# A change to a kernel

A Trainium2 kernel in Tile. Each change is traced through the code before it is run; then its result is given, and at the end why.

## The inputs

From the reference program:

~~~python
D_MODEL = 1024
BATCH = 1
SEQ = 512
DEPTH = 1
HEAD_DIM = D_MODEL // 16
RET_HEADS = 8
NSA_HEADS = 8
NSA_KV_GROUPS = 2
HEADS_PER_GROUP = NSA_HEADS // NSA_KV_GROUPS
RET_WIDTH = RET_HEADS * HEAD_DIM
NSA_WIDTH = NSA_HEADS * HEAD_DIM
MIX_WIDTH = RET_WIDTH + NSA_WIDTH
KV_WIDTH = NSA_KV_GROUPS * HEAD_DIM
RET_CHUNK = 128
RET_ROPE_BASE = 10000.0
NSA_ROPE_BASE = 500000.0
ROPE_DIM = HEAD_DIM // 4
CMP_BLOCK = 32
CMP_STRIDE = 16
CMP_HIDDEN = 256
SLC_BLOCK = 64
SLC_TOPK = 16
WINDOW = 512
NSA_QBLK = 64
NEG = -1e30
BIG = 1e9
EPS = 1e-6
SPLITS = (RET_WIDTH, RET_WIDTH, RET_WIDTH, RET_WIDTH, NSA_WIDTH, 6 * KV_WIDTH, 3 * NSA_HEADS, NSA_WIDTH)
PROJ_WIDTH = sum(SPLITS)
CHUNK = 64
HEAD_DIM_2 = 64
H_SB = 8
H_CH = 8
W_SB = H_SB * HEAD_DIM_2
W_CH = H_CH * HEAD_DIM_2
MIX_WIDTH_2 = W_SB + W_CH
LOOKBACK = 8
BAND = (LOOKBACK + 1) * CHUNK
REL_CLIP = 128
Q_BLOCK = 128
D_FF = 2816
PLE_DIM = 256
NEG_INF = -1e30
_drawn_inputs = setup_inputs
def setup_inputs(seed=0):
    out = dict(first_inputs(seed))
    for name, value in second_inputs(seed + 1).items():
        if name != "x":
            out[name + "_2"] = value
    return out
def setup_inputs(seed=0):
    import zlib
    import numpy as np
    out = dict(_drawn_inputs(seed))
    spreads = {}
    factors = {'g_post': 2.729,
     'cmp_pe_k': 8.0,
     'cmp_w1_k': 2.773,
     'cmp_w2_k': 2.838,
     'cmp_pe_v': 4.865,
     'rel_bias_2': 8.0,
     'g_ffn2_pre_2': 2.855,
     'g_ffn2_post_2': 4.161}
    for name, (base, spread) in spreads.items():
        noise = np.random.default_rng([zlib.crc32(name.encode()), seed]).standard_normal(out[name].shape)
        drawn = base * np.exp(spread * noise) if base else spread * noise
        out[name] = __import__('jax').numpy.asarray(drawn.astype(out[name].dtype))
    for name, factor in factors.items():
        out[name] = (out[name] * factor).astype(out[name].dtype)
    return out
~~~

## The kernel

This version passes the check below. Parts that the changes do not touch are left out, as marked.

~~~python
import math
from contextlib import ExitStack
import numpy as np
import concourse.bass as bass
import concourse.tile as tile
from concourse import mybir
from concourse.bass_utils import run_bass_kernel_spmd as _run
F32 = mybir.dt.float32
F32R = mybir.dt.float32r
I32 = mybir.dt.int32
AF = mybir.ActivationFunctionType
ALU = mybir.AluOpType
AX = mybir.AxisListType
PSUM = bass.MemoryType.PSUM
P = 128
SEQ = 512
D = 1024
NT = SEQ // P
HD = 64
D_FF = 2816
# ... lines 21 to 29 stand in the diff
    if a.shape[1] < 1024:
        a = np.concatenate([a, np.zeros((P, 1024 - a.shape[1]), np.float32)], axis=1)
    return a
def _nsa_perm():
    return np.concatenate([np.arange(h * HD, (h + 1) * HD) for p in range(4) for h in (p, p + 4)])
def weight_items():
    items = []
    def tm(name, src, cols, nks, rows=None):
        k0 = 0
        for i, nk in enumerate(nks):
            def f(inp, k0=k0, nk=nk):
                w = inp[src][0]
                if rows is not None:
                    w = w[rows]
                return _tm(w, cols, k0, nk)
            items.append(((name, i), f))
            k0 += nk
    r = np.arange
    two = [2] * 4
    perm = _nsa_perm()
    for part in (1, 0):
        for h in range(2):
            c0 = part * D + h * 512
# ... lines 53 to 62 stand in the diff
                w = inp[s][0][i * 512:(i + 1) * 512]
                return w.reshape(4, P, 256).transpose(1, 0, 2).reshape(P, 1024)
            items.append((("w1" + which, i), f))
    def f2(inp):
        a = np.stack([inp["cmp_w2_" + s][0].reshape(2, P, HD) for s in "kv"])
# ... lines 68 to 73 stand in the diff
    for i in range(4):
        tm(("rg", i), "w_in", r(1536 + i * P, 1536 + (i + 1) * P), [8])
    for i in range(4):
        tm(("ng", i), "w_in", 3352 + perm[i * P:(i + 1) * P], [8])
    out_rows = np.concatenate([np.arange(512), 512 + perm])
# ... lines 79 to 109 left out
def const_tables():
    a = np.zeros((P, C1_W), np.float32)
# ... lines 112 to 118 stand in the diff
    gq = np.exp(t[:, None] * lg[None, :]) * HD ** -0.5
    gk = np.exp(-t[:, None] * lg[None, :])
    a[:, 896:928] = gq.reshape(NT, P, 8).transpose(1, 0, 2).reshape(P, 32)
# ... lines 122 to 128 stand in the diff
    a[:, 1128] = (i >= 31)
    a[:, 1129] = -0.5
    b = np.zeros((P, C2_W), np.float32)
# ... lines 132 to 138 stand in the diff
    f = lambda s: np.asarray(inp[s])
    host = {k: np.asarray(v) for k, v in inp.items()}
    out = {"wpack": np.stack([fn(host) for _, fn in ITEMS])}
    out["x"] = f("x")[0]
    out["ct"] = np.ascontiguousarray(f("c")[0].reshape(8, P).T)
# ... lines 144 to 155 left out
    rb = f("rel_bias_2")[0]
# ... lines 157 to 164 left out
class Prog:
    def __init__(self, ctx, nc, tc, a, out, dbg=None, stop=None):
        self.nc, self.tc, self.a, self.out = nc, tc, a, out
        self.dbg = dbg or {}
        self.stop = stop
        self.sb = ctx.enter_context(tc.tile_pool(name="sb", bufs=1))
        self.ps = ctx.enter_context(tc.tile_pool(name="ps", bufs=8, space=PSUM))
        self.dr = ctx.enter_context(tc.tile_pool(name="dr", bufs=1, space=bass.MemoryType.DRAM))
        self.n = 0
        self.dma_at = 0
        self.split_at = 0
        self.get_at = 0
        self.raw = {}
        self.hl = {}
        self.RA, self.SA = 6, 2
    def name(self, s):
        self.n += 1
        return f"{s}_{self.n}"
    def U(self, shape, dt=F32, s="u"):
        return self.sb.tile(shape, dt, name=self.name(s), tag="u", bufs=N_UNITS)
    def S(self, shape, dt=F32, s="s"):
        return self.sb.tile(shape, dt, name=self.name(s), tag="s", bufs=N_SMALL)
    def T(self, shape, dt=F32, s="t", bufs=12):
        return self.sb.tile(shape, dt, name=self.name(s), tag="t", bufs=bufs)
# ... lines 189 to 195 stand in the diff
            t = self.U([P, 1024], F32, "raw")
            self.nc.sync.dma_start(t, self.a["wpack"][self.dma_at])
            self.raw[self.dma_at] = t
            self.dma_at += 1
# ... lines 200 to 221 left out
    def mm3(self, out, ah, al, bh, bl, start, stop):
        mm = self.nc.tensor.matmul
        mm(out, ah, bh, start=start, stop=False)
        mm(out, ah, bl, start=False, stop=False)
        mm(out, al, bh, start=False, stop=stop)
    def tm_group(self, name, nks, lhs, banks, ncols=512, tail=0, done=None):
        toks = list(range(len(banks)))
        nk_all = sum(nks)
        k = 0
        def one(it, kk, kg, t):
            h, l = it
            ah, al = lhs(kg, t)
            c = slice(kk * ncols, (kk + 1) * ncols)
            self.mm3(banks[t][:, :ncols], ah, al, h[:, c], l[:, c], kg == 0, kg == nk_all - 1)
        n = len(nks)
        for i in range(n - tail):
            it = self.get((name, i))
            for kk in range(nks[i]):
                for t in toks:
                    one(it, kk, k + kk, t)
                    yield
            k += nks[i]
        if tail:
            its = [self.get((name, i)) for i in range(n - tail, n)]
            for t in toks:
                kg = k
                for it, nk in zip(its, nks[n - tail:]):
                    for kk in range(nk):
                        one(it, kk, kg, t)
                        kg += 1
                        yield
                if done:
                    done(t)
        elif done:
            for t in toks:
                done(t)
    def fm_tile(self, name, xh, xl, bank, c0=0, c1=512, it=None):
# ... lines 259 to 261 left out
        mm = self.nc.tensor.matmul
# ... lines 263 to 269 left out
    def bank_transpose(self, src, xh, xl, t):
        nc = self.nc
        for q in range(2):
            b = self.B("tp")
            for j in range(4):
                k = 4 * q + j
                nc.tensor.transpose(b[:, j * P:(j + 1) * P], src[:, k * P:(k + 1) * P], self.ident)
            for u in range(2):
                hv = xh[2 * q + u][:, :, t * P:(t + 1) * P]
                lv = xl[2 * q + u][:, :, t * P:(t + 1) * P]
                bv = b[:, u * 256:(u + 1) * 256].rearrange("p (k c) -> p k c", k=2)
                nc.scalar.activation(hv, bv, AF.Copy)
                nc.vector.tensor_tensor(lv, bv, hv.bitcast(F32), op=ALU.subtract)
    def new_x(self):
        return ([self.U([P, 2, 512], F32R, "xh") for _ in range(4)], [self.U([P, 2, 512], F32R, "xl") for _ in range(4)])
    def row(self, s, off=0):
        t = self.U([P, 1024], F32, "row")
        src = self.a[s]
        self.nc.gpsimd.dma_start(t, bass.AP(tensor=src.tensor, offset=src.offset + off, ap=[[0, P], [1, 1024]]))
        return t
    def rstd(self, ss, n, eps=EPS):
        r = self.T([P, 1])
        self.nc.gpsimd.tensor_scalar(r, ss, 1.0 / n, eps, op0=ALU.mult, op1=ALU.add)
        r2 = self.T([P, 1])
        self.nc.gpsimd.tensor_tensor(r2, r, self.nh, op=ALU.pow)
        return r2
# ... lines 296 to 300 left out
        b.ss = self.T([P, NT, 4], F32, "ss")
        b.fg, b.x, b.xn, b.r = {}, {}, {}, {}
        b.xh = b.xl = None
        return b
    def post_half(self, b, t, h, bank, gate=None):
# ... lines 306 to 309 left out
        junk = self.S([P, 512], F32, "junk")
        nc.scalar.activation(junk, src, AF.Square, accum_out=b.ss[:, t, h:h + 1])
        nc.vector.tensor_tensor(b.fg[t][:, h * 512:(h + 1) * 512], src, b.grow[:, h * 512:(h + 1) * 512], op=ALU.mult)
    def post_stage(self, b, t, stage):
# ... lines 314 to 318 left out
        elif stage == 2:
# ... lines 320 to 328 left out
            junk = b.fg[t]
# ... lines 330 to 350 left out
    def load_x(self, b):
        for t in range(NT):
            b.x[t] = self.U([P, 1024], F32, "xres")
            self.nc.gpsimd.dma_start(b.x[t], b.xsrc(t))
# ... lines 355 to 362 left out
        for _ in group(done):
# ... lines 364 to 370 left out
def run_all(g):
    for _ in g:
        pass
def weave(main, fill, ratio=1.0):
    acc = 0.0
    for n in main:
        acc += ratio * (1 if n is None else n)
        while acc >= 1.0:
            acc -= 1.0
            next(fill, None)
def chain(*gs):
    for g in gs:
        yield from g
def bview(ap, shape):
    return ap.to_broadcast(shape)
class Part1(Prog):
    def load_consts(self):
# ... lines 388 to 395 stand in the diff
        o = C1[key] - P
        return self.k1[:, o:o + w]
    def rope_tables(self):
        nc = self.nc
        pi = self.C([P, 5], I32, "pos")
# ... lines 401 to 444 left out
    def modulation(self, part, cb, epilogue):
        for h in range(2):
            b = self.B("ada")
            yield from self.tm_group(("ada", part, h), [2] * 4, lambda k, t: (self.ch[:, k, :], self.cl[:, k, :]), [b])
            epilogue(h, b)
# ... lines 450 to 462 stand in the diff
        self.ch = self.U([P, 8, P], F32R, "ch")
        self.cl = self.U([P, 8, P], F32R, "cl")
# ... lines 465 to 499 stand in the diff
            hv = dh[u][:, :, t * P:(t + 1) * P]
            lv = dl[u][:, :, t * P:(t + 1) * P]
            bv = b[:, u * 256:(u + 1) * 256].rearrange("p (k c) -> p k c", k=2)
            nc.scalar.activation(hv, bv, AF.Copy)
            nc.vector.tensor_tensor(lv, bv, hv.bitcast(F32), op=ALU.subtract)
    def rot_ret(self, bank, dec, t):
        nc = self.nc
        qs = self.S([P, 8, 2, 32], F32, "qs")
# ... lines 508 to 512 left out
        cs, sn = self.cosd[:, t], self.sind[:, t]
# ... lines 514 to 521 left out
    def rot16(self, qs, n, t, rows=P):
# ... lines 523 to 525 left out
        cs = self.cos16[:rows, t].rearrange("p a c -> p (a c)")
# ... lines 527 to 532 left out
    def two(self, s):
        return [self.U([P, 2, 512], F32R, s) for _ in range(2)]
    def proj_ret(self):
        nc = self.nc
        self.qh, self.ql, self.kh, self.kl = (self.two(s) for s in ("qh", "ql", "kh", "kl"))
        self.rv = [self.U([P, 8, 128], F32R, "rv") for _ in range(NT)]
        decq, deck = self.k1s("decq", 32), self.k1s("deck", 32)
        def rot(banks, dec, dh, dl):
            for t in range(NT):
                r = self.rot_ret(banks[t], dec, t)
                yield
                self.tr4(r, dh, dl, t)
                yield
        def vout(banks):
            for t in range(NT):
# ... lines 548 to 550 left out
                nc.vector.tensor_scalar(m, m, 1.0 / 64, None, op0=ALU.mult)
                vs = self.S([P, 8, 64], F32, "vs")
                nc.vector.tensor_tensor(vs, v3, m[:, :, None].to_broadcast([P, 8, 64]), op=ALU.subtract)
                nc.scalar.activation(self.rv[t][:, :, 0:64], vs, AF.Copy)
                nc.vector.tensor_tensor(self.rv[t][:, :, 64:128], vs, self.rv[t][:, :, 0:64].bitcast(F32), op=ALU.subtract)
# ... lines 556 to 567 stand in the diff
        self.nqh, self.nql = self.two("nqh"), self.two("nql")
        b = [self.B("nq") for _ in range(NT)]
        yield from self.tm_group("nq", [2] * 4, self.lhs_x, b)
# ... lines 571 to 577 stand in the diff
            nq_out(t)
            yield
        self.kTh = self.U([P, 2, 512], F32R, "kTh")
        self.kTl = self.U([P, 2, 512], F32R, "kTl")
        self.vsw = [self.U([P, 2, 2, 2, 128], F32R, "vsw") for _ in range(2)]
        b = [self.B("kvsw") for _ in range(NT)]
        yield from self.tm_group("kvsw", [2] * 4, self.lhs_x, b)
        for t in range(NT):
            v = b[t].rearrange("p (s kv c) -> p s kv c", s=2, kv=2)
            ks = self.S([P, 4, 64], F32, "ks")
            nc.scalar.activation(ks.rearrange("p (s g) c -> p s (g c)", s=2), v[:, :, 0, :], AF.Copy)
            vv = v[:, :, 1, :].rearrange("p s (g c) -> p s g c", g=2)
            vh = self.vsw[t // 2][:, t % 2, :, :, 0:64]
            nc.scalar.activation(vh, vv, AF.Copy)
            nc.vector.tensor_tensor(self.vsw[t // 2][:, t % 2, :, :, 64:128], vv, vh.bitcast(F32), op=ALU.subtract)
# ... lines 593 to 598 stand in the diff
        self.gl = self.C([P, NT, 24], F32, "gl")
        for t in range(NT):
# ... lines 601 to 607 stand in the diff
                for par in range(2):
                    src = tp[g * 64:(g + 1) * 64, 0:256].rearrange("p (kv m two) -> p kv m two", kv=2, two=2)[:, :, :, par]
                    dst = self.K2[par * 64:(par + 1) * 64, :, g, t * 64:(t + 1) * 64]
                    if par == 0:
                        nc.scalar.activation(dst, src, AF.Copy)
# ... lines 613 to 615 left out
    def compress(self):
# ... lines 617 to 620 left out
        for kv in range(2):
# ... lines 622 to 628 left out
            for u in range(2):
                v = Ff[:, u * 8:(u + 1) * 8].rearrange("p m g n -> p m (g n)")
                nc.scalar.activation(fs[u][:, :, 0, :], v, AF.Copy)
                nc.vector.tensor_tensor(fs[u][:, :, 1, :], v, fs[u][:, :, 0, :].bitcast(F32), op=ALU.subtract)
            FS.append(fs)
# ... lines 634 to 640 stand in the diff
                    m = i * 4 + m4
# ... lines 642 to 649 left out
            tmp = self.S([P, 256], F32, "hf")
            hs = self.S([P, 256], F32, "hs")
# ... lines 652 to 663 stand in the diff
            hid.append((hh, hl))
            yield
# ... lines 666 to 672 stand in the diff
                c = slice(kv * 128 + j * 64, kv * 128 + (j + 1) * 64)
                sel = (lambda z: z[:, j].rearrange("p r n -> p (r n)")[:, 0:M])
                self.mm3(b[0:M, 0:64], sel(hh), sel(hl), wh[:, c], wl[:, c], j == 0, j == 1)
            outs.append(b)
# ... lines 677 to 683 stand in the diff
        nc.gpsimd.memset(self.bdh.bitcast(F32), 0.0)
        nc.gpsimd.memset(self.bdl.bitcast(F32), 0.0)
        for g in range(2):
            r, c = slice(g * 64, g * 64 + 64), slice(g * 32, g * 32 + 32)
            nc.scalar.activation(self.bdh[r, c], tp[0:64, c], AF.Copy)
# ... lines 689 to 693 left out
    def blocks(self, pt):
        H, L, Z = pt
        yield 0, H[:, 0:512], L[:, 0:512]
        yield 1, H[:, 512:896], L[:, 512:896]
# ... lines 698 to 704 stand in the diff
        h, l = {"X": (H[:, 0:512], L[:, 0:512]), "Y": (H[:, 512:1024], L[:, 512:1024]), "Z": (Z[:, 0, :], Z[:, 1, :])}[piece]
        nc.scalar.activation(h, src, AF.Copy)
        nc.vector.tensor_tensor(l, src, h.bitcast(F32), op=ALU.subtract)
    def av(self, bank, pt, v, start, stop):
        for jb, h, l in self.blocks(pt):
# ... lines 710 to 718 left out
    def qk_t(self, bank, c0, jb, qh, ql, kh, kl, rows, first=True):
# ... lines 720 to 722 left out
        mm = self.nc.tensor.matmul
        skip = not first
        mm(o, kh[rows, kc], qh[rows, q], start=first, stop=False, skip_group_check=skip)
        mm(o, kh[rows, kc], ql[rows, q], start=False, stop=False, skip_group_check=skip)
# ... lines 727 to 733 stand in the diff
            if len(srcs) > 1:
                if i == 0:
                    acc = sq
                else:
                    nc.vector.tensor_tensor(acc, acc, sq, op=ALU.add)
# ... lines 739 to 744 left out
        nc.vector.tensor_scalar(vf, b[:, 0:NT * n], 1.0 / count, eps, op0=ALU.mult, op1=ALU.add)
# ... lines 746 to 752 stand in the diff
                                   v.rearrange("p t n -> p (t n)")[:, :, None].to_broadcast([P, NT * n, w]))
# ... lines 754 to 756 left out
    def retention(self):
# ... lines 758 to 760 left out
        self.o_ret = [self.U([P, 2, 512], F32, "oret") for _ in range(2)]
        pts = {}
        banks = {}
        def scores(h, piece):
# ... lines 765 to 771 stand in the diff
                d = b.rearrange("p (a c) -> p a c", a=4)[:, 0:4:3, :]
                nc.vector.tensor_tensor(d, d, rmask[:, None, :].to_broadcast([P, 2, P]), op=ALU.mult)
                self.pt_split(pts[h], "Y", b)
            else:
                jb = 0 if piece == "X" else 2
                self.qk_t(b, 0, jb, qh, ql, kh, kl, r)
# ... lines 778 to 784 stand in the diff
        rs = {}
        def norm_a(p):
            rs[p] = self.feature_rstd([self.o_ret[p // 2][:, p % 2]], ones64[:, 0:P:64], 2, HD, 1e-5)
# ... lines 788 to 811 left out
    def sm_scores(self, st, it, qh, ql, kh, kl, rows, add):
# ... lines 813 to 819 stand in the diff
        mm(b[:, :n], ql[rows, q], kh[rows, 0:n], start=False, stop=True)
        pr = self.S([P, 512], F32, "pr")
        m = st["m"]
        i0, i1 = b[:, :n], add(it)
        o = pr[:, :n]
        if len(i1.shape) == 3:
# ... lines 826 to 834 stand in the diff
        m, pr, n = st["m"], st["p"][it], (it + 1) * P
        nc.vector.reciprocal(m[:, it, 3:4], m[:, it, 2:3])
        if gate is None:
            nc.vector.tensor_scalar(pr[:, :n], pr[:, :n], m[:, it, 3:4], None, op0=ALU.mult)
        else:
            nc.vector.tensor_scalar(pr[:, :n], pr[:, :n], m[:, it, 3:4], gate(it), op0=ALU.mult, op1=ALU.mult)
    def sm_trans(self, st, piece):
# ... lines 842 to 848 stand in the diff
            bl = [(1, 1), (1, 2), (1, 3), (3, 3)]
        else:
            bl = [(2, 2), (2, 3)]
        for n, (jb, it) in enumerate(bl):
# ... lines 853 to 875 left out
    def cmp_attention(self):
        nc = self.nc
        e = self.S([P, NT * 24], F32, "ge")
        glf = self.gl.rearrange("p t c -> p (t c)")
        nc.scalar.activation(e, glf, AF.Exp, scale=-1.0)
        nc.vector.tensor_scalar(e, e, 1.0, None, op0=ALU.add)
        nc.vector.reciprocal(glf, e)
# ... lines 883 to 891 stand in the diff
                         self.bdh, self.bdl, True, True)
            s = self.S([P, 8, 32], F32, "cs")
            cm = self.k1s("cmask", 128)[:, t * 32:(t + 1) * 32]
# ... lines 895 to 903 stand in the diff
            gv = gates[:, t, :, 0].rearrange("p (g q) -> p q g", g=2)
            nc.vector.tensor_tensor(mv, mv, gv, op=ALU.mult)
            if t == 0:
                nc.vector.tensor_scalar(m[:, :, 2], m[:, :, 2], vis, None, op0=ALU.mult)
            nc.vector.tensor_tensor(s, s, m[:, :, 2:3].to_broadcast([P, 8, 32]), op=ALU.mult)
            sf = s.rearrange("p h n -> p (h n)")
            for u in range(2):
                nc.tensor.transpose(tps[u][:, t * P:(t + 1) * P], sf[:, u * P:(u + 1) * P], self.ident)
            yield
        self.pch = self.U([P, 2, 512], F32R, "pch")
        self.pcl = self.U([P, 2, 512], F32R, "pcl")
        for u in range(2):
            nc.scalar.activation(self.pch[:, u], tps[u], AF.Copy)
            nc.vector.tensor_tensor(self.pcl[:, u], tps[u], self.pch[:, u].bitcast(F32), op=ALU.subtract)
        yield
    def nsa(self):
        nc = self.nc
        self.o_nsa = [self.U([P, 2, 512], F32, "onsa") for _ in range(2)]
        cm = self.k1s("cm", 512)
        banks = {}
        units = []
        for p in range(4):
            for g in range(2):
                rows = slice(g * 64, g * 64 + 64)
# ... lines 928 to 934 stand in the diff
                            nc.tensor.matmul(b, self.vcr[r, :], src[r, p // 2, :], start=i == 0, stop=False)
                    def finish(st, p=p, g=g, s=s):
                        b = banks[p, g]
                        self.av(b, st["pt"], lambda jb: self.vsw[jb // 2][:, jb % 2, s, g, :], False, s == 1)
                        if s == 1:
                            self.fixup(b, self.o_nsa[p // 2][:, p % 2], g)
                    u = dict(qk=(self.nqh[p // 2][:, p % 2], self.nql[p // 2][:, p % 2], self.kTh[:, s], self.kTl[:, s]),
                             rows=rows, add=lambda it: cm[:, 512 - (it + 1) * P:512],
                             gate=lambda it, head=head, s=s: self.gates[:, it, head, 1 + s:2 + s], finish=finish)
                    if s == 0:
                        u["begin"] = begin
                    units.append(u)
        yield from self.sm_pipeline(units)
# ... lines 948 to 956 left out
        it = self.get((("rg", i), 0) if i < 4 else (("ng", i - 4), 0))
        yield from self.fm_tile(None, self.xh, self.xl, b, it=it)
# ... lines 959 to 969 left out
        self.xh, self.xl = self.new_x()
# ... lines 971 to 978 left out
    def out_proj(self, name, n, grow, xsrc, nxt, tail=3, lhs=None):
        b = self.post_begin(grow, xsrc, nxt)
        self.load_x(b)
        banks = [self.B("o0") for _ in range(NT)]
# ... lines 983 to 989 stand in the diff
    def part1(self):
        self.xs = [self.dr.tile([P, 1024], F32, name=f"xs{t}") for t in range(NT)]
        self.startup()
# ... lines 993 to 1007 stand in the diff
# ... lines 1008 to 1010 left out
        grow2 = self.row("g_ffn1_pre_2")
        self.out_proj("wo", 4, self.gpost, lambda t: self.a["x"][t * P:(t + 1) * P, :], dict(save=True, grow=grow2))
class Part2(Part1):
# ... lines 1014 to 1059 left out
    def qk2(self, nm, scale, dh, dl, half_n=False):
        nc = self.nc
        def out(i, b):
            h, l = dh[i // 2][:, i % 2], dl[i // 2][:, i % 2]
            nc.scalar.activation(h, b, AF.Copy, scale=scale)
            nc.vector.scalar_tensor_tensor(l, b, scale, h.bitcast(F32), op0=ALU.mult, op1=ALU.subtract)
        if half_n:
            its = [self.get(((nm, i), 0)) for i in range(4)]
            bs = [self.B(nm) for _ in range(4)]
            for c0 in (0, 256):
                for it, b in zip(its, bs):
                    yield from self.fm_tile(None, self.xh, self.xl, b, c0, c0 + 256, it=it)
            for i in range(4):
                out(i, bs[i])
        else:
            for i in range(4):
                it = self.get(((nm, i), 0))
                b = self.B(nm)
                yield from self.fm_tile(None, self.xh, self.xl, b, it=it)
                out(i, b)
# ... lines 1080 to 1087 left out
    def stick(self):
        nc = self.nc
        mm = nc.tensor.matmul
# ... lines 1091 to 1094 left out
        def zs(h):
            p, r = h // 2, slice(64 * (h % 2), 64 * (h % 2) + 64)
            qh, ql = self.qah[p // 2][:, p % 2], self.qal[p // 2][:, p % 2]
            kh, kl = self.kah[p // 2][:, p % 2], self.kal[p // 2][:, p % 2]
            s = st[h] = {"b": {}, "sp": {}}
            T = self.U([P, 1024], F32, "st")
            TZ = self.S([P, 256], F32, "stz")
            s["t"] = {"X": T[:, 0:512], "Y": T[:, 512:1024], "Z": TZ}
            H, L, Z = self.new_pt()
# ... lines 1104 to 1110 stand in the diff
                    mm(b[:, c0:c0 + P], idr, sneg, start=False, stop=True, skip_group_check=True)
                w = 256 if piece == "Z" else 512
                t = s["t"][piece]
# ... lines 1114 to 1124 left out
        def acc(h):
            s = st[h]
            s["pt"] = self.new_pt()
            for piece in "YZX":
# ... lines 1129 to 1138 left out
                w = 256 if piece == "Z" else 512
                t = s["t"][piece]
                nc.scalar.activation(t, b[:, :w], AF.Exp)
                self.pt_split(s["pt"], piece, t)
# ... lines 1143 to 1149 stand in the diff
        for h in range(9):
            gs = []
            if h < 8:
                gs.append(zs(h))
# ... lines 1154 to 1162 left out
    def band(self):
        nc = self.nc
        self.o_b = [self.U([P, 2, 512], F32, "ob") for _ in range(2)]
        rbf = self.C([P, 8], F32, "rbf")
        nc.gpsimd.dma_start(rbf, self.a["rbf"])
        rb = [self.U([P, 4, 256], F32, "rb") for _ in range(2)]
        bm = self.k2[:, 384:512]
# ... lines 1170 to 1172 left out
        for h in range(8):
            p, rows = h // 2, slice(64 * (h % 2), 64 * (h % 2) + 64)
            bias = {}
# ... lines 1176 to 1187 stand in the diff
                                  self.kbh[p // 2][:, p % 2], self.kbl[p // 2][:, p % 2]),
                              rows=rows, add=lambda it, bias=bias: bias["t"][:, 512 - (it + 1) * P:512],
                              gate=None, begin=begin, finish=finish))
        yield from self.sm_pipeline(units)
# ... lines 1192 to 1201 left out
    def ple(self):
        nc = self.nc
        pt = self.U([P, 2, 512], F32, "pt")
# ... lines 1205 to 1221 left out
        banks = [self.B("pg") for _ in range(NT)]
# ... lines 1223 to 1225 left out
        banks1 = [self.B("pg") for _ in range(NT)]
# ... lines 1227 to 1231 left out
    def part2(self):
# ... lines 1233 to 1238 left out
        run_all(self.qk2("qa", HD ** -0.5, self.qah, self.qal, half_n=True))
        run_all(self.qk2("ka", 1.0, self.kah, self.kal))
        self.va = [self.U([P, 8, 128], F32R, "va") for _ in range(NT)]
        run_all(self.v2("va", self.va))
# ... lines 1243 to 1255 stand in the diff
        gc = self.C([P, 8], F32, "gc")
        nc.gpsimd.dma_start(gc, self.a["gout"])
        mh, ml = self.new_x()
# ... lines 1259 to 1261 left out
        self.xh, self.xl = mh, ml
        if self.stop == "mixed2":
            return
        grow = self.row("g_mix_post_2")
        self.out_proj("wo2", 4, grow, lambda t: self.xs[t], dict(save=True, grow=self.row("g_ffn2_pre_2")))
        self.ffn(2, dict(save=True, grow=None))
        self.ple()
# ... lines 1269 to 1275 stand in the diff
            p.part2()
        if dump:
            dump(p)
def kernel(**inputs):
# ... lines 1280 to 1282 left out
    for name, v in layout(inputs).items():
# ... lines 1284 to 1290 stand in the diff
~~~

## The check

Each version is built for the chip and then run in the instruction-level simulator with its race detector on. The run must end, and the outputs must be finite and agree with the reference within bounds. A version can fail by a data race, a semaphore race, a deadlock, NaN or inf, wrong values, a read of memory that it has not written, or a refusal by the build. The simulator fills memory that was never written with NaN and refuses most reads of bytes that still belong to an earlier tile. Tile gives a tile its slot at its first write; tiles of one tag take their slots in the order in which the code first writes them, while other ready work may be reordered; a deadlock over slots is found when the kernel is built. The race detector takes semaphore waits and drains, with what follows from them, as order. Queue order serves between TensorE's matmuls and transposes, except in the row-tile case below; on another engine it does not order a compute instruction's write after an earlier compute instruction's read, whatever the distance. It also counts as data races, when nothing orders them, two engines on one PSUM bank and 32-partition quadrant, reads included; two matmuls from different row tiles of one tiling mode into one bank and quadrant; and two Pool instructions in which different Q7 cores both read or both write the same 16 partitions, the cores being counted from each operand's start partition. A wait on an engine's compute instruction covers its earlier compute instructions. Most reads of SBUF or PSUM bytes last written under another tensor's name are refused, padding included.

## Change 1, to the kernel above

~~~diff
--- before.py
+++ after.py
@@ -21,9 +21,12 @@
 NF = D_FF // P
 NC_CMP = 31
 NEG = -1e30
+BIG = 1e30
 EPS = 1e-6
-N_UNITS = 46
+N_UNITS = 39
 N_SMALL = 8
+N_PT = 6
+W_RET, W_CMP, W_NSA, W_STICK = 3.0, 6.0, 0.8, 1.5
 def _tm(w, cols, k0, nk):
     a = w[k0 * P:(k0 + nk) * P, cols]
     a = a.reshape(nk, P, a.shape[1]).transpose(1, 0, 2).reshape(P, -1)
@@ -53,10 +56,8 @@
             tm(("ada", part, h), "w_ada", r(c0, c0 + 512), two)
     tm("rq", "w_in", r(0, 512), two)
     tm("rk", "w_in", r(512, 1024), two)
+    tm("kvg", "w_in", np.concatenate([r(2560, 2816), r(3328, 3352)]), [3, 3, 2])
     tm("rv", "w_in", r(1024, 1536), two)
-    tm("nq", "w_in", 2048 + perm, two)
-    tm("kvsw", "w_in", r(2560 + 256, 2560 + 768), two)
-    tm("kvg", "w_in", np.concatenate([r(2560, 2816), r(3328, 3352)]), [3, 3, 2])
     for which in ("k", "v"):
         for i in range(4):
             def f(inp, i=i, s="cmp_w1_" + which):
@@ -68,6 +69,8 @@
         a = a.transpose(2, 0, 1, 3).reshape(P, 256)
         return np.concatenate([a, np.zeros((P, 768), np.float32)], axis=1)
     items.append((("w2", 0), f2))
+    tm("nq", "w_in", 2048 + perm, two)
+    tm("kvsw", "w_in", r(2560 + 256, 2560 + 768), two)
     for h in range(2):
         c0 = 2 * D + h * 512
         tm(("ada", 2, h), "w_ada", r(c0, c0 + 512), two)
@@ -112,7 +115,7 @@
     i = np.arange(P)
     a[:, 0:128] = np.eye(P)
     a[:, 128:256] = (i[:, None] <= i[None, :])
-    a[:, 256 + 384:768] = np.where(i[None, :] <= i[:, None], 0.0, NEG)
+    a[:, 256 + 384:768] = np.where(i[None, :] <= i[:, None], 0.0, BIG)
     a[:, 768:896] = (i[:, None] // 64 == i[None, :] // 64)
     lg = np.log1p(-np.power(2.0, -5.0 - np.arange(8)))
     t = np.arange(SEQ)
@@ -122,7 +125,7 @@
     a[:, 928:960] = gk.reshape(NT, P, 8).transpose(1, 0, 2).reshape(P, 32)
     n = np.arange(32)
     ok = (16 * n[None, :] + 31 <= t[:, None]) & (n[None, :] < NC_CMP)
-    a[:, 960:1088] = np.where(ok, 0.0, NEG).reshape(NT, P, 32).transpose(1, 0, 2).reshape(P, 128)
+    a[:, 960:1088] = np.where(ok, 0.0, BIG).reshape(NT, P, 32).transpose(1, 0, 2).reshape(P, 128)
     f = np.float32
     a[:, 1088:1120] = np.power(f(10000.0), -(np.arange(32, dtype=f) / f(32)))[None]
     a[:, 1120:1128] = np.power(f(500000.0), -(np.arange(8, dtype=f) / f(8)))[None]
@@ -132,7 +135,7 @@
     b[:, 0:128] = np.where(i[:, None] < i[None, :], 0.0, NEG)
     b[:, 128:256] = np.where(i[:, None] >= i[None, :], -1.0, 0.0)
     b[:, 256:384] = -1.0
-    b[:, 384:512] = np.where((i[:, None] // 64 >= i[None, :] // 64), 0.0, NEG)
+    b[:, 384:512] = np.where((i[:, None] // 64 >= i[None, :] // 64), 0.0, BIG)
     b[:, 512:640] = 1.0
     return a, b
 def layout(inp):
@@ -189,7 +192,7 @@
     def C(self, shape, dt=F32, s="c"):
         n = self.name(s)
         return self.sb.tile(shape, dt, name=n, tag=n, bufs=1)
-    def B(self, s="b"):
+    def B(self, s="b", tag="mm"):
         return self.ps.tile([P, 512], F32, name=self.name(s), tag="ps")
     def dma_to(self, i):
         while self.dma_at < min(i, len(ITEMS)):
@@ -388,8 +391,6 @@
         nc, a = self.nc, self.a
         self.ident = self.C([P, P], F32, "ident")
         nc.scalar.dma_start(self.ident, a["k1"][:, 0:P])
-        self.nh = self.C([P, 1], F32, "nh")
-        nc.gpsimd.memset(self.nh, -0.5)
         self.k1 = self.U([P, 1008], F32, "k1")
         nc.scalar.dma_start(self.k1, a["k1"][:, P:C1_W])
     def k1s(self, key, w):
@@ -450,13 +451,8 @@
     def startup(self):
         nc, a = self.nc, self.a
         ct = self.C([P, 8], F32, "ct")
-        nc.scalar.dma_start(ct, a["ct"])
-        self.load_consts()
-        xt = []
-        for t in range(NT):
-            xt.append(self.U([P, 1024], F32, "x0"))
-            nc.scalar.dma_start(xt[t], a["x"][t * P:(t + 1) * P, :])
-        b_sc, gp, b_sh = self.row("b_ada", 1024), self.row("g_pre"), self.row("b_ada", 0)
+        nc.sync.dma_start(ct, a["ct"])
+        self.dma_to(8)
         cs = self.C([P, 8], F32, "cs")
         nc.scalar.preload_act_table_set("silu_and_others")
         nc.scalar.activation(cs, ct, AF.Silu)
@@ -465,35 +461,44 @@
         cbc = cs[:, :, None].to_broadcast([P, 8, P])
         nc.scalar.activation(self.ch, cbc, AF.Copy)
         nc.vector.tensor_tensor(self.cl, cbc, self.ch.bitcast(F32), op=ALU.subtract)
+        b_sc, gp = self.row("b_ada", 1024), self.row("g_pre")
         ss = self.T([P, NT])
-        r = []
-        self.dma_to(4)
-        for t in range(NT):
-            junk = self.U([P, 1024], F32, "junk")
-            nc.scalar.activation(junk, xt[t], AF.Square, accum_out=ss[:, t:t + 1])
-            r.append(self.rstd(ss[:, t:t + 1], D))
-        self.rope_tables()
+        r, xt = [], []
+        self.nh = self.C([P, 1], F32, "nh")
+        nc.gpsimd.memset(self.nh, -0.5)
+        def load_x():
+            for t in range(NT):
+                xt.append(self.U([P, 1024], F32, "x0"))
+                nc.sync.dma_start(xt[t], a["x"][t * P:(t + 1) * P, :])
+                junk = self.U([P, 1024], F32, "junk")
+                nc.scalar.activation(junk, xt[t], AF.Square, accum_out=ss[:, t:t + 1])
+                r.append(self.rstd(ss[:, t:t + 1], D))
         def ep_scale(h, bank):
             c = slice(h * 512, (h + 1) * 512)
             nc.vector.tensor_tensor(b_sc[:, c], bank, b_sc[:, c], op=ALU.add)
             nc.vector.scalar_tensor_tensor(gp[:, c], b_sc[:, c], 1.0, gp[:, c], op0=ALU.add, op1=ALU.mult)
+            if h == 0:
+                load_x()
             for t in range(NT):
                 nc.vector.scalar_tensor_tensor(xt[t][:, c], xt[t][:, c], r[t], gp[:, c], op0=ALU.mult, op1=ALU.mult)
+        run_all(self.modulation(1, None, ep_scale))
+        b_sh = self.row("b_ada", 0)
+        self.load_consts()
+        self.rope_tables()
+        self.xh, self.xl = self.new_x()
         def ep_shift(h, bank):
             c = slice(h * 512, (h + 1) * 512)
             nc.vector.tensor_tensor(b_sh[:, c], bank, b_sh[:, c], op=ALU.add)
-        run_all(self.modulation(1, None, ep_scale))
+            for t in range(NT):
+                nc.vector.tensor_tensor(xt[t][:, c], xt[t][:, c], b_sh[:, c], op=ALU.add)
+                self.tr4(xt[t][:, c], self.xh[2 * h:2 * h + 2], self.xl[2 * h:2 * h + 2], t)
         run_all(self.modulation(0, None, ep_shift))
-        self.xh, self.xl = self.new_x()
-        for t in range(NT):
-            nc.vector.tensor_tensor(xt[t], xt[t], b_sh, op=ALU.add)
-            self.bank_transpose(xt[t], self.xh, self.xl, t)
     def lhs_x(self, k, t):
         c = slice(t * P, (t + 1) * P)
         return self.xh[k // 2][:, k % 2, c], self.xl[k // 2][:, k % 2, c]
     def tr4(self, src, dh, dl, t, n=4):
         nc = self.nc
-        b = self.B("tp")
+        b = self.B("tp", "at")
         for j in range(n):
             nc.tensor.transpose(b[:, j * P:(j + 1) * P], src[:, j * P:(j + 1) * P], self.ident)
         for u in range(n // 2):
@@ -556,12 +561,13 @@
                 yield
         bq = [self.B("rq") for _ in range(NT)]
         run_all(self.tm_group("rq", [2] * 4, self.lhs_x, bq, tail=3))
-        bk = [self.B("rk") for _ in range(NT)]
+        bk = [self.B("rk", "at") for _ in range(NT)]
         weave(rot(bq, decq, self.qh, self.ql), g := self.tm_group("rk", [2] * 4, self.lhs_x, bk), 4.0)
         run_all(g)
+        weave(rot(bk, deck, self.kh, self.kl), g := self.proj_kvg(), 3.0)
+        run_all(g)
         bv = [self.B("rv") for _ in range(NT)]
-        weave(rot(bk, deck, self.kh, self.kl), g := self.tm_group("rv", [2] * 4, self.lhs_x, bv), 4.0)
-        run_all(g)
+        run_all(self.tm_group("rv", [2] * 4, self.lhs_x, bv))
         run_all(vout(bv))
     def proj_nsa(self):
         nc = self.nc
@@ -571,7 +577,7 @@
         b2 = []
         def nq_out(t):
             qs = self.S([P, 8, 64], F32, "nqs")
-            nc.scalar.activation(qs, b[t].rearrange("p (h c) -> p h c", h=8), AF.Copy, scale=HD ** -0.5)
+            nc.scalar.activation(qs, b[t].rearrange("p (h c) -> p h c", h=8), AF.Copy, scale=-HD ** -0.5)
             self.rot16(qs, 8, t)
             self.tr4(qs.rearrange("p h c -> p (h c)"), self.nqh, self.nql, t)
         for t in range(NT):
@@ -593,6 +599,8 @@
             self.rot16(ks, 4, t)
             self.tr4(ks.rearrange("p h c -> p (h c)"), [self.kTh], [self.kTl], t, n=2)
             yield
+    def proj_kvg(self):
+        nc = self.nc
         b = [self.B("kvg") for _ in range(NT)]
         yield from self.tm_group("kvg", [3, 3, 2], self.lhs_x, b, ncols=280)
         self.K2 = self.U([P, 2, 2, 256], F32, "K2")
@@ -601,7 +609,7 @@
             ks = self.S([P, 256], F32, "kcs")
             nc.scalar.activation(ks, b[t][:, 0:256], AF.Copy)
             nc.vector.tensor_copy(self.gl[:, t, :], b[t][:, 256:280])
-            tp = self.B("tp")
+            tp = self.B("tp", "at")
             for j in range(2):
                 nc.tensor.transpose(tp[:, j * P:(j + 1) * P], ks[:, j * P:(j + 1) * P], self.ident)
             for g in range(2):
@@ -634,7 +642,7 @@
             yield
         hid = []
         for kv, nm in enumerate("kv"):
-            b = self.B("hid")
+            b = self.B("hid", "at")
             for i in range(4):
                 h, l = self.get(("w1" + nm, i))
                 for m4 in range(4):
@@ -652,12 +660,12 @@
             nc.scalar.activation(tmp[0:64, :], b[64:128, 0:256], AF.Copy)
             nc.vector.tensor_tensor(hs[0:64, :], b[0:64, 0:256], tmp[0:64, :], op=ALU.add)
             nc.scalar.activation(hs[0:64, :], hs[0:64, :], AF.Silu)
-            tp = self.B("tp")
+            tp = self.B("tp", "at")
             for j in range(2):
                 nc.tensor.transpose(tp[:, j * 64:(j + 1) * 64], hs[0:64, j * P:(j + 1) * P], self.ident[0:64, 0:64])
             tv = tp[:, 0:128].rearrange("p (j n) -> p j n", j=2)
-            hh = self.S([P, 2, 2, 64], F32R, "hh")
-            hl = self.S([P, 2, 2, 64], F32R, "hl")
+            hb = self.S([P, 2, 2, 2, 64], F32R, "hb")
+            hh, hl = hb[:, 0], hb[:, 1]
             for r in range(2):
                 nc.scalar.activation(hh[:, :, r, :], tv, AF.Copy)
                 nc.vector.tensor_tensor(hl[:, :, r, :], tv, hh[:, :, r, :].bitcast(F32), op=ALU.subtract)
@@ -666,7 +674,7 @@
         wh, wl = self.get(("w2", 0))
         outs = []
         for kv in range(2):
-            b = self.B("w2")
+            b = self.B("w2", "at")
             hh, hl = hid[kv]
             M = 64 if kv == 0 else 128
             for j in range(2):
@@ -677,7 +685,7 @@
         kcs = self.S([P, 1, 64], F32, "kcs")
         nc.scalar.activation(kcs[0:64, 0, :], outs[0][0:64, 0:64], AF.Copy)
         self.rot16(kcs[0:64], 1, 4, rows=64)
-        tp = self.B("tp")
+        tp = self.B("tp", "at")
         nc.tensor.transpose(tp[0:64, 0:64], kcs[0:64, 0, :], self.ident[0:64, 0:64])
         self.bdh = self.C([P, 64], F32R, "bdh")
         self.bdl = self.C([P, 64], F32R, "bdl")
@@ -698,7 +706,8 @@
         yield 2, Z[:, 0, :], Z[:, 1, :]
         yield 3, H[:, 896:1024], L[:, 896:1024]
     def new_pt(self):
-        return (self.U([P, 1024], F32R, "pth"), self.U([P, 1024], F32R, "ptl"), self.S([P, 2, 256], F32R, "ptz"))
+        h, l = (self.sb.tile([P, 1024], F32R, name=self.name("pt"), tag="pt", bufs=N_PT) for _ in range(2))
+        return h, l, self.sb.tile([P, 2, 256], F32R, name=self.name("pz"), tag="pz", bufs=N_PT // 2)
     def pt_split(self, pt, piece, src):
         nc = self.nc
         H, L, Z = pt
@@ -727,7 +736,7 @@
         mm(o, kl[rows, kc], qh[rows, q], start=False, stop=True, skip_group_check=skip)
     def feature_rstd(self, srcs, sel, n, count, eps):
         nc = self.nc
-        b = self.B("var")
+        b = self.B("var", "at")
         for i, o in enumerate(srcs):
             sq = self.S([P, 512], F32, "sq")
             nc.scalar.activation(sq, o, AF.Square)
@@ -746,7 +755,7 @@
         nc.gpsimd.tensor_tensor(vf, vf, self.nh.to_broadcast([P, NT * n]), op=ALU.pow)
         return v
     def spread(self, v, n):
-        b = self.B("sp")
+        b = self.B("sp", "at")
         w = P // n
         rep = self.S([P, 512], F32, "rep")
         self.nc.vector.tensor_copy(rep.rearrange("p (a w) -> p a w", w=w),
@@ -765,7 +774,7 @@
             p, r = h // 2, slice(64 * (h % 2), 64 * (h % 2) + 64)
             qh, ql = self.qh[p // 2][:, p % 2], self.ql[p // 2][:, p % 2]
             kh, kl = self.kh[p // 2][:, p % 2], self.kl[p // 2][:, p % 2]
-            b = self.B("rs")
+            b = self.B("rs", "at")
             if piece == "Y":
                 self.qk_t(b, 0, 1, qh, ql, kh, kl, r)
                 self.qk_t(b, 384, 3, qh, ql, kh, kl, r)
@@ -778,7 +787,7 @@
                 nc.vector.tensor_tensor(b[:, 0:P], b[:, 0:P], rmask, op=ALU.mult)
                 self.pt_split(pts[h], piece, b[:, 0:512 - jb * P])
         def out(h):
-            banks[h] = self.B("ro")
+            banks[h] = self.B("ro", "at")
             self.av(banks[h], pts.pop(h), lambda jb: self.rv[jb][:, h, :], True, True)
             o = self.o_ret[h // 4][:, (h // 2) % 2]
             self.fixup(banks.pop(h), o, h % 2)
@@ -813,7 +822,7 @@
         nc = self.nc
         n = (it + 1) * P
         q = slice(it * P, (it + 1) * P)
-        b = self.B("sc")
+        b = self.B("sc", "at")
         mm = nc.tensor.matmul
         mm(b[:, :n], qh[rows, q], kh[rows, 0:n], start=True, stop=False)
         mm(b[:, :n], qh[rows, q], kl[rows, 0:n], start=False, stop=False)
@@ -826,9 +835,8 @@
             a = i1.shape[1]
             i0 = i0.rearrange("p (a c) -> p a c", a=a)
             o = o.rearrange("p (a c) -> p a c", a=a)
-        nc.vector.tensor_tensor_reduce(o, i0, i1, 1.0, NEG, op0=ALU.add, op1=ALU.max, accum_out=m[:, it, 0:1])
-        nc.vector.tensor_scalar(m[:, it, 1:2], m[:, it, 0:1], -1.0, None, op0=ALU.mult)
-        nc.scalar.activation(pr[:, :n], pr[:, :n], AF.Exp, bias=m[:, it, 1:2], accum_out=m[:, it, 2:3])
+        nc.vector.tensor_tensor_reduce(o, i0, i1, 1.0, BIG, op0=ALU.add, op1=ALU.min, accum_out=m[:, it, 0:1])
+        nc.scalar.activation(pr[:, :n], pr[:, :n], AF.Exp, bias=m[:, it, 0:1], scale=-1.0, accum_out=m[:, it, 2:3])
         st["p"][it] = pr
     def sm_scale(self, st, it, gate):
         nc = self.nc
@@ -842,7 +850,7 @@
         nc = self.nc
         if "pt" not in st:
             st["pt"] = self.new_pt()
-        b = self.B("tp")
+        b = self.B("tp", "at")
         if piece == "X":
             bl = [(0, it) for it in range(4)]
         elif piece == "Y":
@@ -883,9 +891,9 @@
         gates = self.gl.rearrange("p t (h b) -> p t h b", b=3)
         self.gates = gates
         vis = self.k1s("vis", 1)
-        tps = [self.B("ct") for _ in range(2)]
+        tps = [self.B("ct", "at") for _ in range(2)]
         for t in range(NT):
-            b = self.B("cs")
+            b = self.B("cs", "at")
             for p in range(4):
                 q = slice(t * P, (t + 1) * P)
                 self.mm3(b[:, p * 64:(p + 1) * 64], self.nqh[p // 2][:, p % 2, q], self.nql[p // 2][:, p % 2, q],
@@ -895,9 +903,9 @@
             nc.vector.tensor_tensor(s, b[:, 0:256].rearrange("p (h n) -> p h n", h=8),
                                     cm[:, None, :].to_broadcast([P, 8, 32]), op=ALU.add)
             m = self.T([P, 8, 3], F32, "cm")
-            nc.vector.tensor_reduce(m[:, :, 0], s, axis=AX.X, op=ALU.max)
+            nc.vector.tensor_reduce(m[:, :, 0], s, axis=AX.X, op=ALU.min)
             nc.vector.tensor_tensor(s, s, m[:, :, 0:1].to_broadcast([P, 8, 32]), op=ALU.subtract)
-            nc.scalar.activation(s, s, AF.Exp)
+            nc.scalar.activation(s, s, AF.Exp, scale=-1.0)
             nc.vector.tensor_reduce(m[:, :, 1], s, axis=AX.X, op=ALU.add)
             nc.vector.reciprocal(m[:, :, 2], m[:, :, 1])
             mv = m[:, :, 2].rearrange("p (q g) -> p q g", g=2)
@@ -928,7 +936,7 @@
                 head = p + 4 * g
                 for s in range(2):
                     def begin(p=p, g=g):
-                        b = banks[p, g] = self.B("no")
+                        b = banks[p, g] = self.B("no", "at")
                         rr = (p % 2) * 64 + g * 32
                         r = slice(rr, rr + 32)
                         for i, src in enumerate((self.pch, self.pcl)):
@@ -983,7 +991,7 @@
         run_all(self.tm_group((name, 0), [2] * n, lhs or self.lhs_x, banks))
         for t in range(NT):
             self.post_half(b, t, 0, banks[t])
-        banks1 = [self.B("o1") for _ in range(NT)]
+        banks1 = [self.B("o1", "at") for _ in range(NT)]
         xh, xl = self.boundary(b, lambda done: self.tm_group((name, 1), [2] * n, lhs or self.lhs_x, banks1, tail=tail,
                                                              done=lambda t: done(t, banks1[t])))
         self.xh, self.xl = xh, xl
@@ -993,15 +1001,14 @@
         if self.stop == "startup":
             return
         self.proj_ret()
-        f = self.proj_nsa()
-        weave(self.retention(), f, 3.0)
+        f = chain(self.compress(), self.proj_nsa())
+        weave(self.retention(), f, W_RET)
         run_all(f)
         if self.stop == "ret":
             return
-        run_all(self.compress())
         f = self.proj_gates()
-        weave(self.cmp_attention(), f, 6.0)
-        weave(self.nsa(), f, 0.8)
+        weave(self.cmp_attention(), f, W_CMP)
+        weave(self.nsa(), f, W_NSA)
         run_all(f)
         if self.stop == "nsa":
             return
@@ -1104,7 +1111,7 @@
             s["sph"] = {"X": H[:, 0:512], "Y": H[:, 512:1024], "Z": Z[:, 0, :]}
             s["spl"] = {"X": L[:, 0:512], "Y": L[:, 512:1024], "Z": Z[:, 1, :]}
             for piece in "YZX":
-                b = s["b"][piece] = self.B("z")
+                b = s["b"][piece] = self.B("z", "at")
                 for jb in ((1, 3) if piece == "Y" else ((2,) if piece == "Z" else (0,))):
                     c0 = pos[jb][1]
                     self.qk_t(b, c0, jb, qh, ql, kh, kl, r, first=c0 == 0)
@@ -1143,7 +1150,7 @@
                 yield
         def out(h):
             s = st.pop(h)
-            b = self.B("ao")
+            b = self.B("ao", "at")
             self.av(b, s["pt"], lambda jb: self.va[jb][:, h, :], True, True)
             self.fixup(b, self.o_a[h // 4][:, (h // 2) % 2], h % 2)
             yield
@@ -1176,12 +1183,12 @@
             def begin(h=h, bias=bias):
                 bt = self.S([P, 512], F32, "bias")
                 nc.gpsimd.memset(bt[:, 0:256], 0.0)
-                nc.vector.tensor_scalar(bt[:, 256:384], rb[h // 4][:, h % 4, 0:128], rbf[:, h:h + 1], None, op0=ALU.subtract)
-                nc.vector.scalar_tensor_tensor(bt[:, 384:512], rb[h // 4][:, h % 4, 128:256], rbf[:, h:h + 1], bm,
-                                               op0=ALU.subtract, op1=ALU.add)
+                nc.vector.tensor_scalar(bt[:, 256:512], rb[h // 4][:, h % 4, :], rbf[:, h:h + 1], -1.0,
+                                        op0=ALU.subtract, op1=ALU.mult)
+                nc.gpsimd.tensor_tensor(bt[:, 384:512], bt[:, 384:512], bm, op=ALU.add)
                 bias["t"] = bt
             def finish(st, h=h):
-                b = self.B("bo")
+                b = self.B("bo", "at")
                 self.av(b, st["pt"], lambda jb: self.vb[jb][:, h, :], True, True)
                 self.fixup(b, self.o_b[h // 4][:, (h // 2) % 2], h % 2)
             units.append(dict(qk=(self.qbh[p // 2][:, p % 2], self.qbl[p // 2][:, p % 2],
@@ -1243,13 +1250,13 @@
         nc.scalar.preload_act_table_set("natural_log_exp_and_others")
         def fill():
             self.qbh, self.qbl = self.two("qbh"), self.two("qbl")
-            yield from self.qk2("qb", HD ** -0.5, self.qbh, self.qbl)
+            yield from self.qk2("qb", -HD ** -0.5, self.qbh, self.qbl)
             self.kbh, self.kbl = self.two("kbh"), self.two("kbl")
             yield from self.qk2("kb", 1.0, self.kbh, self.kbl)
             self.vb = [self.U([P, 8, 128], F32R, "vb") for _ in range(NT)]
             yield from self.v2("vb", self.vb)
         f = fill()
-        weave(self.stick(), f, 1.5)
+        weave(self.stick(), f, W_STICK)
         run_all(f)
         if self.stop == "stick":
             return
@@ -1269,7 +1276,6 @@
         assert self.get_at == len(ITEMS)
 def program(nc, tc, a, out, stop=None, dump=None):
     with ExitStack() as ctx:
-        ctx.enter_context(tc.manual_schedule())
         p = Part2(ctx, nc, tc, a, out, stop=stop)
         p.part1()
         if stop not in ("startup", "ret", "nsa", "mixed1", "wo"):
@@ -1284,7 +1290,7 @@
         arrays[f"in_{name}_dram"] = v
         a[name] = nc.dram_tensor(f"in_{name}_dram", v.shape, mybir.dt.from_np(v.dtype), kind="ExternalInput").ap()
     out = nc.dram_tensor("out_0_dram", (SEQ, D), F32, kind="ExternalOutput").ap()
-    with tile.TileContext(nc) as tc:
+    with tile.TileContext(nc, schedule_with_timeline_sim=True) as tc:
         program(nc, tc, a, out)
     r = _run(nc, [arrays], core_ids=[0])
     return r.results[0]["out_0_dram"].reshape(1, SEQ, D)
~~~

### Trace

1. Hunks in order.
- Constants: `BIG`, `N_UNITS` 46 to 39, `N_PT = 6`, weave ratios.
- Weight items: `kvg` before `rv`; `nq` and `kvsw` after `w2`.
- Tables: `cm`, `cmask` and the band mask take `+BIG`.
- `B` gains a `tag` argument; the body still says `tag="ps"`.
- `startup`: `nh` moves, x loads move into `ep_scale`, shift and transposes go per half through `tr4`.
- `proj_kvg` is split off and woven with the rk rotation.
- `nq` and `qb` scales are negated.
- `compress`: one `hb` tile replaces `hh` and `hl`; it is woven with retention.
- `new_pt` gets tags `pt` and `pz`.
- Softmax uses min and `scale=-1.0`; the band bias is negated.
- `manual_schedule` goes; `schedule_with_timeline_sim=True` comes.

2. Weight order. Consumption is rq, rk (`run_all(g)` finishes it), then `proj_kvg`, then rv, then `chain(self.compress(), self.proj_nsa())`, which gives w1k, w1v, w2, nq, kvsw. The list reads rq, rk, kvg, rv, w1k, w1v, w2, nq, kvsw, ada 2. They match item for item. In startup ada 1 still precedes ada 0.

3. Startup: is anything read before it is written? `self.nh` is memset before `load_x` is called, and `rstd` inside `load_x` is its first reader. `r` and `xt` are lists filled at h = 0, before `for t in range(NT)` multiplies with `r[t]`. At h = 1 `load_x` is not repeated. `ident` and `k1` are loaded by `load_consts()` after `modulation(1)` and before `rope_tables` and the first `tr4`. In the T tag, `ss` and four `r2` are held, plus one transient `r`, against 12.

4. Transposed halves. The old `bank_transpose` put column block k = 4q+j into `xh[2q+u]`. The new call passes `xt[t][:, c]` with c = h*512 and `self.xh[2 * h:2 * h + 2]`. For h = 1, j = 2 the source is block 6, landing in `dh[1]`, which is `xh[3]`, first half; the old form gives k = 6, q = 1, u = 1, the same. At h = 0 only columns 0..511 are shifted, and only those are transposed.

5. PSUM with one tag of 8. `B(..., "at")` ignores its tag, so a count is needed. rk holds 4 banks. The first main step of the new weave reads `bk[0]` in `rot_ret`; then acc = 3 and kvg writes its banks 0, 1, 2. Held: bk[1..3] and three kvg banks, six. `tr4` takes a seventh; three more steps open kvg bank 3. Held afterwards: 3 + 4 = 7, or 8 during a transpose, and each further `rot_ret` frees one. Rotation has eight yields, so 24 kvg steps of 32 run inside it; the `tp` banks of kvg come only after all bk banks are read. Then rv takes four. No ninth bank is asked for.

6. `compress` beside retention. It holds one `hid` bank, or two `outs` and then at most one of them beside the `tp`, fewer than the four of nq. Afterwards nq and kvsw hold four each in turn, as they did beside the same retention code. S slots: `hb` is 2*2*2*64*4 = 2048 bytes, one slot, and two are held where four were before. K2 and `gl` are complete before the chain starts, since `run_all(g)` ends `proj_kvg`. `rot16(kcs[0:64], 1, 4, rows=64)` reads a table made in startup.

7. `hb` shape: `hb[:, 0]` is [P,2,2,64]. `hh[:, :, r, :]` for r = 0, 1 covers all of it, and `z[:, j].rearrange("p r n -> p (r n)")` is contiguous. The matmul reads no unwritten byte.

8. Softmax algebra. With q negated, b = -s. The tile after the add is -s + mask, masked entries near 1e30. `op1=ALU.min` from initial BIG gives m = -max(s). The activation computes exp(-(-s) + m) = exp(s - max). Masked: exp(-1e30 + m) = 0. Dropping `m[:, it, 1:2]` leaves no printed reader of column 1; `reciprocal` reads column 2.

9. Compressed attention: s = -score + mask, minus its min, then `scale=-1.0`: exp(max - like difference), at most 1. In a row with nothing visible every entry is 1e30, the difference is 0, and the sum is 32; `vis` zeroes t = 0 rows below 31. Finite. `nqh` feeds this path too, and its mask became BIG in the same diff.

10. Band: `tensor_scalar(... rbf, -1.0, subtract, mult)` gives -(rb - rbf) over 256 columns; Pool adds BIG where masked in columns 384:512. All operands are SBUF, so Pool can reach them. The Vector write and the Pool read-write cross engines on one tile, which Tile orders. `qk2("qb", -HD ** -0.5)` gives h and l both from scale*b. The `stick` mask remains NEG and its `qa` keeps its sign, so those agree.

11. pt slots: three pairs. In `stick`, `zs(h)` opens one for its `sph` and `spl`, `acc(h-1)` opens one while the pair of `zs(h-1)` lives: three. If `out(h-1)` closes the iteration, two are free at the next. The line placing it is left out. Each piece is [P,2,256], 2 KiB, one `pz` per pair. For `sm_pipeline` the depth is left out.

12. Space. Units and pt: before 46*4 = 184 KiB; now 39*4 + 6*4 + 3*2 = 186 KiB. S stays 8*2 = 16. The sum is 202 KiB before T and C, against about 208 KiB usable by the Trainium skill's page on SBUF. C tiles are partly in left-out lines, so the total cannot be formed. The printed ones (`ident` 512, `bdh`, `bdl` 256 each, `gl` 384, small ones) come to under 2 KiB; growth is 2 KiB.

13. Unit slots. During retention: xh/xl 8, q/k 8, rv 4, oret 2, K2 and k1, rope, ch and cl, 27 in all, plus compress's `Ff` tiles and splits and the weight stream. By kvsw, nq 4, kT 2 and vsw 2 come in, but K2 and the splits have gone and first-half q/k tiles go when heads 0..3 end. The stream's depth (`RA, SA = 6, 2`) is applied in left-out lines, and so is the ffn, which had 46 units and now has 39. No printed line shows a cycle; the possibility stays open.

14. Scheduling. With `manual_schedule` gone, instructions may be reordered, but dependencies on tiles, slot releases and semaphores come from Tile. Printed code has no hand-written waits to lose. `begin`'s 32-row matmuls and `av` share a bank with full-height ones, a different tiling mode, and both write one tile in dependency order.

15. Weighing. Signs, masks, weight order, indices and banks close on printed lines. What remains is the drop to 39 units in unseen phases (deadlock), then space. The riskiest new access is the read of `xt[t][:, c]` and `r[t]` in `ep_scale`, closed by `if h == 0: load_x()` ahead of it. The forecast is a pass.

Verdict before the run: it passes the check (chance of passing: 66 in 100).

### Result

The version passed the check.

## Why change 1 passed

A near version deadlocked:

~~~text
DeadlockException: Deadlock detected!
Tile tp_154_651 (needed by I-652, InstMatmult from kernel.py::502) is waiting for a slot of tag 'at' of pool 'ps' (bufs=4); all of that tag's slots are held by rk_144_621, rk_145_622, rk_146_623, rk_147_624.
If the tiles on a line above must be live at the same time, raise bufs= for their tag or give some of them another tag.
  line 1291, in kernel: with tile.TileContext(nc, schedule_with_timeline_sim=True) as tc:
~~~

From that version to this one:

~~~diff
--- before.py
+++ after.py
@@ -24,6 +24,7 @@
 BIG = 1e30
 EPS = 1e-6
-N_UNITS = 46
+N_UNITS = 39
 N_SMALL = 8
+N_PT = 6
 W_RET, W_CMP, W_NSA, W_STICK = 3.0, 6.0, 0.8, 1.5
 def _tm(w, cols, k0, nk):
@@ -171,5 +172,5 @@
         self.stop = stop
         self.sb = ctx.enter_context(tc.tile_pool(name="sb", bufs=1))
-        self.ps = ctx.enter_context(tc.tile_pool(name="ps", bufs=4, space=PSUM))
+        self.ps = ctx.enter_context(tc.tile_pool(name="ps", bufs=8, space=PSUM))
         self.dr = ctx.enter_context(tc.tile_pool(name="dr", bufs=1, space=bass.MemoryType.DRAM))
         self.n = 0
@@ -193,5 +194,5 @@
         return self.sb.tile(shape, dt, name=n, tag=n, bufs=1)
     def B(self, s="b", tag="mm"):
-        return self.ps.tile([P, 512], F32, name=self.name(s), tag=tag)
+        return self.ps.tile([P, 512], F32, name=self.name(s), tag="ps")
     def dma_to(self, i):
         while self.dma_at < min(i, len(ITEMS)):
@@ -664,6 +665,6 @@
                 nc.tensor.transpose(tp[:, j * 64:(j + 1) * 64], hs[0:64, j * P:(j + 1) * P], self.ident[0:64, 0:64])
             tv = tp[:, 0:128].rearrange("p (j n) -> p j n", j=2)
-            hh = self.S([P, 2, 2, 64], F32R, "hh")
-            hl = self.S([P, 2, 2, 64], F32R, "hl")
+            hb = self.S([P, 2, 2, 2, 64], F32R, "hb")
+            hh, hl = hb[:, 0], hb[:, 1]
             for r in range(2):
                 nc.scalar.activation(hh[:, :, r, :], tv, AF.Copy)
@@ -706,5 +707,6 @@
         yield 3, H[:, 896:1024], L[:, 896:1024]
     def new_pt(self):
-        return (self.U([P, 1024], F32R, "pth"), self.U([P, 1024], F32R, "ptl"), self.S([P, 2, 256], F32R, "ptz"))
+        h, l = (self.sb.tile([P, 1024], F32R, name=self.name("pt"), tag="pt", bufs=N_PT) for _ in range(2))
+        return h, l, self.sb.tile([P, 2, 256], F32R, name=self.name("pz"), tag="pz", bufs=N_PT // 2)
     def pt_split(self, pt, piece, src):
         nc = self.nc
~~~

The easiest place to break is PSUM during the rq/rk weave. `bk = [self.B("rk", "at") for _ in range(NT)]` and `tr4`'s `b = self.B("tp", "at")` would draw on one tag. The ratio 4.0 opens all four rk banks after the first `rot_ret`, before the first `tr4`.

With `bufs=4` and `tag=tag`, those four hold every `at` slot. The message says exactly this: `tp_154_651` waits while `rk_144_621` to `rk_147_624` hold them. In code order, rk's readers come only in the next weave, after that transpose.

The passing version ignores the argument: `tag="ps"` with `bufs=8`. After rq bank 0 is read, three rq banks, four rk banks and one `tp` make exactly eight. In the rk/kvg weave, three rk banks, four kvg banks and one `tp` again make at most eight.

The rule is that a tag's slots must cover its tiles live together. It comes from the message.

The near diff also changes `N_UNITS`, `hb` and `new_pt`. The message names none of these. Whether the near version would build with only the PSUM lines changed was not run.

On a chip. No chip run of this version is shown, and a pass in the simulator leaves that open.

The trace in hindsight. Step 5 decided it: it saw that `B` ignores its tag and counted at most eight banks. It counted the rk/kvg weave and left out the tighter-looking rq/rk weave, where the near version stopped; that one also peaks at 3 + 4 + 1 = 8. The sums of steps 6, 12 and 13 recount to 2048 bytes, 202 KiB and 27 units. Step 11 rested on left-out lines for the order in `stick` and the depth of `sm_pipeline`, step 12 for the C tiles, step 13 for stream depth and ffn. The pass settles those slot and space doubts for the build.

To carry over. When a change adds tags to a PSUM pool or reweaves code over it, check whether the allocator really uses the tag, then count at each weave the accumulation banks still unread plus the transpose bank against that tag's `bufs`.
